# Letting every expert but the first take its place by load: the place table on the GpSimd engine, the sync engine's first landings, and the side work inside the first gate/up product

A Trainium2 kernel in raw Bass, reviewed for correctness before it was run.

## The reference

~~~python
import jax, jax.numpy as jnp
from jax import lax
import numpy as np
D_MODEL = 1024
BATCH = 1
SEQ = 256
DEPTH = 1
CHUNK = 64
Q_BLOCK = 128
DSA_HEADS = 8
DSA_HEAD_DIM = D_MODEL // DSA_HEADS
IDX_HEADS = 8
IDX_DIM = 64
IDX_TOPK_MAX = 256
GLA_HEADS = 4
GLA_DK = D_MODEL // 2 // GLA_HEADS
GLA_DV = D_MODEL // GLA_HEADS
GATE_RANK = 16
GATE_TAU = 16.0
N_EXPERTS = 32
TOP_K = 4
D_FF = D_MODEL
SWIGLU_LIMIT = 7.0
SWIGLU_ALPHA = 1.702
EXPERT_BLOCK = 128
EPS = 1e-6
IN_SIZES = (DSA_HEADS * DSA_HEAD_DIM, DSA_HEADS * DSA_HEAD_DIM, DSA_HEADS * DSA_HEAD_DIM,
            IDX_HEADS * IDX_DIM, IDX_DIM, IDX_HEADS,
            GLA_HEADS * GLA_DK, GLA_HEADS * GLA_DK, GLA_HEADS * GLA_DV, GLA_HEADS * GLA_DV,
            GATE_RANK, D_MODEL, D_MODEL)
IN_WIDTH = sum(IN_SIZES)
kernel_name = 'hybrid_dsa_gla_moe_adaln_block'
def _rmsnorm(x, g):
    xf = x.astype(jnp.float32)
    y = xf * lax.rsqrt(jnp.mean(xf * xf, axis=-1, keepdims=True) + EPS)
    return (y * g.astype(jnp.float32)).astype(x.dtype)
def _dsa(q, k, v, qi, ki, wi):
    B, T, H, dh = q.shape
    topk = min(IDX_TOPK_MAX, T // 4)
    nb = T // Q_BLOCK
    kchunk = jnp.arange(T) // CHUNK
    qi = qi * (IDX_DIM ** -0.5)
    wi = wi * (IDX_HEADS ** -0.5)
    gather = jax.vmap(lambda t, i: t[i])
    def blocks(t):
        return t.reshape((B, nb, Q_BLOCK) + t.shape[2:]).swapaxes(0, 1)
    def one_block(args):
        qb, qib, wb, blk = args
        qchunk = (blk * Q_BLOCK + jnp.arange(Q_BLOCK)) // CHUNK
        vis = kchunk[None, :] <= qchunk[:, None]
        rel = jax.nn.relu(jnp.einsum('bqhd,bsd->bqhs', qib, ki).astype(jnp.float32))
        score = jnp.einsum('bqhs,bqh->bqs', rel, wb.astype(jnp.float32))
        score = jnp.where(vis[None], score, -jnp.inf)
        _, sel = lax.top_k(score, topk)
        sel_vis = kchunk[sel] <= qchunk[None, :, None]
        ks = gather(k, sel)
        vs = gather(v, sel)
        logits = jnp.einsum('bqhd,bqkhd->bqhk', qb, ks).astype(jnp.float32) * (dh ** -0.5)
        logits = jnp.where(sel_vis[:, :, None, :], logits, -jnp.inf)
        p = jax.nn.softmax(logits, axis=-1).astype(vs.dtype)
        return jnp.einsum('bqhk,bqkhd->bqhd', p, vs)
    out = lax.map(one_block, (blocks(q), blocks(qi), blocks(wi), jnp.arange(nb)))
    return out.swapaxes(0, 1).reshape(B, T, H * dh)
def _gla(q, k, v, log_a):
    dtype = v.dtype
    B, T, H, DK = q.shape
    DV = v.shape[-1]
    n = T // CHUNK
    def chunks(t):
        return t.astype(jnp.float32).reshape(B, n, CHUNK, H, t.shape[-1]).transpose(1, 0, 3, 2, 4)
    qc = chunks(q) * (DK ** -0.5)
    kc = chunks(k)
    vc = chunks(v)
    G = jnp.cumsum(chunks(log_a), axis=-2)
    causal = jnp.tril(jnp.ones((CHUNK, CHUNK), dtype=bool))
    def step(S, inp):
        qn, kn, vn, gn = inp
        g_last = gn[:, :, -1:, :]
        qe = qn * jnp.exp(gn)
        A = jnp.einsum('bhid,bhjd->bhij', qe, kn * jnp.exp(-gn))
        A = jnp.where(causal, A, 0.0)
        o = jnp.einsum('bhij,bhjv->bhiv', A, vn) + jnp.einsum('bhid,bhdv->bhiv', qe, S)
        S = S * jnp.exp(g_last).swapaxes(-1, -2) + jnp.einsum('bhjd,bhjv->bhdv', kn * jnp.exp(g_last - gn), vn)
        return S, o
    S0 = jnp.zeros((B, H, DK, DV), jnp.float32)
    _, o = lax.scan(step, S0, (qc, kc, vc, G))
    return o.transpose(1, 0, 3, 2, 4).reshape(B, T, H, DV).astype(dtype)
def _moe(h, router_w, router_b, w_gate_up, b_gate_up, w_down, b_down):
    B, T, D = h.shape
    N = B * T
    xt = h.reshape(N, D)
    logits = (xt @ router_w + router_b).astype(jnp.float32)
    top_v, top_e = lax.top_k(logits, TOP_K)
    wts = jax.nn.softmax(top_v, axis=-1)
    n_assign = N * TOP_K
    flat_e = top_e.reshape(-1)
    order = jnp.argsort(flat_e)
    sorted_e = flat_e[order]
    tok = (order // TOP_K).astype(jnp.int32)
    sorted_w = wts.reshape(-1)[order]
    gs = jnp.bincount(flat_e, length=N_EXPERTS).astype(jnp.int32)
    ps = ((gs + EXPERT_BLOCK - 1) // EXPERT_BLOCK) * EXPERT_BLOCK
    off = jnp.cumsum(gs) - gs
    poff = jnp.cumsum(ps) - ps
    pad_pos = poff[sorted_e] + (jnp.arange(n_assign, dtype=jnp.int32) - off[sorted_e])
    n_blocks = -(-n_assign // EXPERT_BLOCK) + N_EXPERTS
    P = n_blocks * EXPERT_BLOCK
    ptok = jnp.full((P,), N, jnp.int32).at[pad_pos].set(tok)
    pw = jnp.zeros((P,), jnp.float32).at[pad_pos].set(sorted_w)
    blk_e = jnp.minimum(jnp.searchsorted(jnp.cumsum(ps), jnp.arange(n_blocks) * EXPERT_BLOCK, side='right'),
                        N_EXPERTS - 1)
    xpad = jnp.concatenate([xt, jnp.zeros((1, D), xt.dtype)], axis=0)
    xs = xpad[ptok].reshape(n_blocks, EXPERT_BLOCK, D)
    def expert_block(args):
        xb, e = args
        hgu = xb @ w_gate_up[e] + b_gate_up[e]
        gate, up = jnp.split(hgu, 2, axis=-1)
        gate = jnp.minimum(gate, SWIGLU_LIMIT)
        up = jnp.clip(up, -SWIGLU_LIMIT, SWIGLU_LIMIT)
        act = (up + 1.0) * (gate * jax.nn.sigmoid(SWIGLU_ALPHA * gate))
        return act @ w_down[e] + b_down[e]
    ys = lax.map(expert_block, (xs, blk_e)).reshape(P, D)
    out = jax.ops.segment_sum(ys * pw[:, None].astype(ys.dtype), ptok, num_segments=N + 1)[:N]
    return out.reshape(B, T, D)
def _layer(x, c, w_ada, b_ada, norm1_g, w_in, w_gate_lr, b_gate, gla_norm_g, w_branch_a, w_branch_b,
           w_out, norm2_g, router_w, router_b, w_gate_up, b_gate_up, w_down, b_down):
    B, T, _ = x.shape
    mod = (jax.nn.silu(c) @ w_ada + b_ada)[:, None, :]
    sh1, sc1, gt1, sh2, sc2, gt2 = jnp.split(mod, 6, axis=-1)
    h = _rmsnorm(x, norm1_g) * (1.0 + sc1) + sh1
    proj = h @ w_in
    split_pts = np.cumsum(IN_SIZES)[:-1].tolist()
    qa, ka, va, qi, ki, wi, qb, kb, vb, gb, lr, ga, gbm = jnp.split(proj, split_pts, axis=-1)
    def heads(t, nh):
        return t.reshape(B, T, nh, -1)
    ya = _dsa(heads(qa, DSA_HEADS), heads(ka, DSA_HEADS), heads(va, DSA_HEADS),
              heads(qi, IDX_HEADS), ki, wi)
    log_a = jax.nn.log_sigmoid((lr @ w_gate_lr + b_gate).astype(jnp.float32)) / GATE_TAU
    ob = _gla(heads(qb, GLA_HEADS), heads(kb, GLA_HEADS), heads(vb, GLA_HEADS), heads(log_a, GLA_HEADS))
    yb = (_rmsnorm(ob, gla_norm_g) * jax.nn.silu(heads(gb, GLA_HEADS))).reshape(B, T, -1)
    merged = jax.nn.sigmoid(ga) * (ya @ w_branch_a) + jax.nn.sigmoid(gbm) * (yb @ w_branch_b)
    x = x + gt1 * (merged @ w_out)
    h2 = _rmsnorm(x, norm2_g) * (1.0 + sc2) + sh2
    x = x + gt2 * _moe(h2, router_w, router_b, w_gate_up, b_gate_up, w_down, b_down)
    return x
def setup_inputs(seed: int = 0) -> dict:
    key = jax.random.key(seed)
    ks = jax.random.split(key, 24)
    D = D_MODEL
    def nrm(k, shape, scale):
        return jax.random.normal(k, shape, jnp.float32) * scale
    return {
        'x': nrm(ks[0], (BATCH, SEQ, D), 1.0),
        'c': nrm(ks[1], (BATCH, D), 1.0),
        'w_ada': nrm(ks[2], (DEPTH, D, 6 * D), D ** -0.5),
        'b_ada': nrm(ks[3], (DEPTH, 6 * D), 0.02),
        'norm1_g': 1.0 + nrm(ks[4], (DEPTH, D), 0.02),
        'w_in': nrm(ks[5], (DEPTH, D, IN_WIDTH), D ** -0.5),
        'w_gate_lr': nrm(ks[6], (DEPTH, GATE_RANK, GLA_HEADS * GLA_DK), GATE_RANK ** -0.5),
        'b_gate': nrm(ks[7], (DEPTH, GLA_HEADS * GLA_DK), 0.1),
        'gla_norm_g': 1.0 + nrm(ks[8], (DEPTH, GLA_DV), 0.02),
        'w_branch_a': nrm(ks[9], (DEPTH, DSA_HEADS * DSA_HEAD_DIM, D), (DSA_HEADS * DSA_HEAD_DIM) ** -0.5),
        'w_branch_b': nrm(ks[10], (DEPTH, GLA_HEADS * GLA_DV, D), (GLA_HEADS * GLA_DV) ** -0.5),
        'w_out': nrm(ks[11], (DEPTH, D, D), D ** -0.5),
        'norm2_g': 1.0 + nrm(ks[12], (DEPTH, D), 0.02),
        'router_w': nrm(ks[13], (DEPTH, D, N_EXPERTS), D ** -0.5),
        'router_b': nrm(ks[14], (DEPTH, N_EXPERTS), 0.01),
        'w_gate_up': nrm(ks[15], (DEPTH, N_EXPERTS, D, 2 * D_FF), D ** -0.5),
        'b_gate_up': nrm(ks[16], (DEPTH, N_EXPERTS, 2 * D_FF), 0.02),
        'w_down': nrm(ks[17], (DEPTH, N_EXPERTS, D_FF, D), D_FF ** -0.5),
        'b_down': nrm(ks[18], (DEPTH, N_EXPERTS, D), 0.02),
        'final_g': 1.0 + nrm(ks[19], (D,), 0.02),
    }
def reference(x, c, w_ada, b_ada, norm1_g, w_in, w_gate_lr, b_gate, gla_norm_g, w_branch_a, w_branch_b,
              w_out, norm2_g, router_w, router_b, w_gate_up, b_gate_up, w_down, b_down, final_g):
    for l in range(DEPTH):
        x = _layer(x, c, w_ada[l], b_ada[l], norm1_g[l], w_in[l], w_gate_lr[l], b_gate[l], gla_norm_g[l],
                   w_branch_a[l], w_branch_b[l], w_out[l], norm2_g[l], router_w[l], router_b[l],
                   w_gate_up[l], b_gate_up[l], w_down[l], b_down[l])
    return _rmsnorm(x, final_g)
_drawn_inputs = setup_inputs
def setup_inputs(seed=0):
    import zlib
    import numpy as np
    out = dict(_drawn_inputs(seed))
    spreads = {}
    factors = {'gla_norm_g': 3.889,
     'b_gate_up': 6.732,
     'b_down': 8.0,
     'final_g': 7.897,
     'router_b': 3.764}
    for name, (base, spread) in spreads.items():
        noise = np.random.default_rng([zlib.crc32(name.encode()), seed]).standard_normal(out[name].shape)
        drawn = base * np.exp(spread * noise) if base else spread * noise
        out[name] = __import__('jax').numpy.asarray(drawn.astype(out[name].dtype))
    for name, factor in factors.items():
        out[name] = (out[name] * factor).astype(out[name].dtype)
    return out
~~~

## The kernel before

This version passed the check below.

Parts that the change does not touch are left out, as marked.

~~~python
import itertools
import math
from contextlib import ExitStack
import concourse.bass as bass
from concourse import mybir
F32 = mybir.dt.float32
I32 = mybir.dt.int32
BF16 = mybir.dt.bfloat16
ALU = mybir.AluOpType
ACT = mybir.ActivationFunctionType
AX = mybir.AxisListType
ds = bass.ds
P = 128
CHUNK = 64
EPS = 1e-6
IDX_DIM = 64
GATE_TAU = 16.0
TOP_K = 4
LIMIT = 7.0
ALPHA = 1.702
GATE_MOST = LIMIT / (1.0 + math.exp(-ALPHA * LIMIT))
HIDDEN = -1.0e30
GONE = -3.0e38
PAD = -2.0e38
SLOTS = 64
PLAN = (
# ... lines 27 to 44 left out
NUMBER = {name: n for n, (name, _) in enumerate(PLAN)}
TAKER = dict(PLAN)
FIRST = ["ada0", "ada1", "ada2", "colA", "xT0", "xT2", "ada3", "colB", "xT1", "xT3"]
TAKEN = [(name, TAKER[name]) for name in FIRST] + PLAN[10:]
OUT_COUNT = {name: 1 + sum(1 for _, w in TAKEN[:n] if w == who) for n, (name, who) in enumerate(TAKEN)}
PIECES = (
# ... lines 51 to 58 left out
PIECE_NO = {(kind, c): n for n, (kind, c, _) in enumerate(PIECES)}
def hybrid_block(nc, x, c, w_ada, b_ada, norm1_g, w_in, w_gate_lr, b_gate, gla_norm_g, w_branch_a, w_branch_b, w_out,
                 norm2_g, router_w, router_b, w_gate_up, b_gate_up, w_down, b_down, final_g, out):
    _, T, D = x.shape
    TT, KT = T // P, D // P
    H = D // P
    IH = 8
    GH = 4
    DV = D // GH
    NCH = T // CHUNK
    RANK = w_gate_lr.shape[1]
    E = w_gate_up.shape[1]
    MAXB = E + T * TOP_K // SLOTS
# ... lines 72 to 83 left out
    x2_store = nc.dram_tensor("x2_store", [T, D], F32, kind="Internal").ap()
    with ExitStack() as ctx:
        KB = 1024
# ... lines 87 to 89 left out
        def sem(name):
            return ctx.enter_context(nc.semaphore(name))
# ... lines 92 to 97 left out
        G = sb("G", 72, [P, GH * T])
# ... lines 99 to 102 left out
        S = [None, sb("S1", 72, [P, GH * DV]), sb("S2", 84, [P, GH * DV]), sb("S3", 92, [P, GH * DV])]
# ... lines 104 to 107 left out
        AT = sb("AT", 96, [P, 512])
# ... lines 109 to 155 left out
        def small(name, shape, dt=F32):
# ... lines 157 to 160 left out
            m_at[0] += (n * 4 + 31) // 32 * 32 / KB
            assert base + m_at[0] * KB <= 229368
            return t
        params = small("params", [P, 4 * KT + GH])
        ccol, bcol = params[:, 0:KT], params[:, KT:3 * KT]
# ... lines 166 to 200 left out
        ends = [0, MAXB + 1, 2 * (MAXB + 1), 2 * (MAXB + 1) + E, 2 * (MAXB + 1) + 2 * E, 2 * (MAXB + 1) + 2 * E + 1]
        table_e, table_w, table_x, table_used, table_n = (table[0:1, a:b] for a, b in zip(ends, ends[1:]))
        sorts_row = small("sorts_row", [P, E])
        sorts_col = small("sorts_col", [3 * E, 1])
        place_of = small("place_of", [3 * E, E])
        key_row = sb("key_row", 187, [P, E])
        ranks = sb("ranks", 188, [P, TT, E])
# ... lines 208 to 214 left out
        blocks_col, key_col, rank_col, place_col, place16, first_col, first1, end_col = (
            sb(n, 149.375 + i / 32, [3 * E, 1]) for i, n in enumerate(
                ("blocks_col", "key_col", "rank_col", "place_col", "place16", "first_col", "first1", "end_col")))
        expert_no = small("expert_no", [3 * E, 1])
        of_block = small("of_block", [3 * E, MAXB + 1])
        primer = small("primer", [P, 14])
        iota = small("iota", [P, SLOTS])
        warm = small("warm", [P, 2])
        param_rows = sb("param_rows", 144, [4 * KT + GH, P])
        gt2q = sb("gt2q", 149.75, [P, 512])
        pick = sb("pick", 151.75, [P, TT, SLOTS], BF16)
        part = [sb(f"part{i}", at, [P, TT, D], BF16) for i, at in enumerate((120, 124, 190))]
        left = sb("left", 160, [P, TT, D])
        weighed = sb("weighed", 140, [P, D])
# ... lines 229 to 242 left out
        junk2 = sb("junk2", 132, [P, D])
        landing = [sb(f"landing{i}", at, [P, 2, 2048]) for i, at in enumerate((168, 104, 152))]
        fgl = sb("fgl", 168, [P, D])
        bank = [ctx.enter_context(nc.psum_tensor(f"bank{i}", [P, 512], F32)) for i in range(8)]
# ... lines 247 to 272 left out
        unit_landed = [sem(f"unit_landed{n}") for n in range(6)]
        x2_kept, x2_back = sem("x2_kept"), sem("x2_back")
        gu_in = [sem(f"gu_in{j}") for j in range(8)]
        dn_in = [sem(f"dn_in{j}") for j in range(4)]
# ... lines 277 to 279 left out
        bias3_ready = sem("bias3_ready")
        part_ready, left_ready, gate_ready, esel_ready, scaled_act, scaled_dve = (sem(n) for n in ("part_ready", "left_ready", "gate_ready", "esel_ready", "scaled_act", "scaled_dve"))
        sel_ready, gath_full, gx_out, gxT_full, xg_out = (
            sem(n) for n in ("sel_ready", "gath_full", "gx_out", "gxT_full", "xg_out"))
        selw_ready, selwT_full, selw_out = sem("selw_ready"), sem("selwT_full"), sem("selw_out")
        gu_full, gcl_ready, ucl_ready, sig_ready, gs_ready, act_ready = (
            sem(n) for n in ("gu_full", "gcl_ready", "ucl_ready", "sig_ready", "gs_ready", "act_ready"))
        actT_full, actT_out, y_full, y_out, sc_full = (
            sem(n) for n in ("actT_full", "actT_out", "y_full", "y_out", "sc_full"))
        numbers_ready, zrow_ready = sem("numbers_ready"), sem("zrow_ready")
        iota_ready, add_done, last_full = sem("iota_ready"), sem("add_done"), sem("last_full")
        fss_ready, fvar_ready, froot_ready, rs_ready, stored = (
            sem(n) for n in ("fss_ready", "fvar_ready", "froot_ready", "rs_ready", "stored"))
        def tile(name):
            return bank[NUMBER[name] % 8]
        def wait_tile(eng, name):
            eng.wait_ge(tile_full, NUMBER[name] + 1)
        def wait_read(eng, name):
            if name.startswith("sum"):
                eng.wait_ge(modq_ready, int(name[3:]) + 1)
            else:
                wait_tile(eng, name)
        def wait_out(eng, name):
            eng.wait_ge(out_act if TAKER[name] == "A" else out_dve, OUT_COUNT[name])
        class Steps:
            def __init__(self, eng, own):
                self.eng, self.own, self.count, self.last = eng, own, {}, None
            def __call__(self, ins, signal=None):
# ... lines 308 to 310 left out
                self.last = (signal, self.count[signal.name])
            def settle(self):
                self.eng.wait_ge(*self.last)
        block = ctx.enter_context(nc.Block())
        @block.sync
        def _(sp):
            def load_expert_piece(e, j):
# ... lines 318 to 320 left out
                else:
                    i = j - 8
                    w = w_down[0, e, (i // 2) * 4 * P:(i // 2 + 1) * 4 * P, :].rearrange("(p r) n -> p r n", r=4)
                    sp.dma_start(dn_slot[i][:], w[:, 2 * (i % 2):2 * (i % 2) + 2, :]).then_inc(dn_in[i], 16)
            def land(e, n):
                w, rows, r = ((w_gate_up, slice(n * 2 * P, (n + 1) * 2 * P), 2) if n < 4 else
                              (w_down, slice((n - 4) * 4 * P, (n - 3) * 4 * P), 4))
                src = w[0, e, rows, :] if isinstance(e, int) else w[0, ds(e, 1), rows, :].rearrange("a p n -> (a p) n")
                sp.dma_start(landing[n % 3][:].rearrange("p a n -> p (a n)"),
                             src.rearrange("(p r) n -> p (r n)", r=r)).then_inc(unit_landed[n], 16)
            for n, (kind, i, last) in enumerate(PIECES):
                if n >= NP2:
                    wait_read(sp, PIECES[n - NP2][2])
                sp.dma_start(piece[n % NP2][:], piece_source(kind, i)).then_inc(piece_in[n % NP2], 16)
                if n == 3:
                    sp.dma_start(wsm[:, :, 0:96], columns(w_in, col["ki"], 96)).then_inc(wsm_in, 16)
                    sp.dma_start(wsm[:, :, 96:P], columns(w_in, col["lr"], 32)).then_inc(wsm_in, 16)
                if n == 4:
                    sp.dma_start(wgl[:], w_gate_lr[0]).then_inc(wgl_in, 16)
                if n == 7:
                    sp.dma_start(gng[:], gla_norm_g[0:1, :].to_broadcast([P, DV])).then_inc(late_in, 16)
                    sp.dma_start(wr[:], router_w[0].rearrange("(k p) n -> p k n", p=P)).then_inc(late_in, 16)
                    sp.dma_start(rb[:], router_b[0:1, :]).then_inc(late_in, 16)
                if kind in ("wa", "wb"):
                    wait_tile(sp, "o3")
                    load_expert_piece(0, 8 + 2 * (kind == "wb") + i)
            for j in range(8):
                user = [last for n, (_, _, last) in enumerate(PIECES) if n % NP2 == j // 2][-1]
                wait_read(sp, user)
                load_expert_piece(0, j)
            second_unit_in_place = [gu_in[1], gu_in[3], gu_in[5], gu_in[7], dn_in[1], dn_in[3]]
            for t in range(TT):
                sp.wait_ge(x2_ready, 2 * t + 2)
                sp.dma_start(x2_store[t * P:(t + 1) * P, :], xs[:, t, :]).then_inc(x2_kept, 16)
            sp.wait_ge(h2_ready, 4)
            sp.wait_ge(gate_ready, 3)
            land(1, 0)
            sp.wait_ge(x2_kept, 32)
            sp.wait_ge(gath_full, 1)
            sp.wait_ge(part_ready, 3 * TT)
            sp.wait_ge(left_ready, 2 * TT)
            land(1, 1)
            land(1, 2)
            def expert_at(place):
                return sp.value_load(table_x[0:1, ds(place, 1)], min_val=0, max_val=E - 1)
            def land_rest(place):
                expert = expert_at(place)
                for n in range(3, 6):
                    sp.wait_ge(second_unit_in_place[n - 3], 16 * place + 16)
                    land(expert, n)
            sp.wait_ge(tables_ready, 1)
            with sp.Fori(1, E - 1) as place:
                land_rest(place)
                expert = expert_at(sp.snap(place + 1))
                for n in range(3):
                    sp.wait_ge(second_unit_in_place[n + 3], 16 * place + 16)
                    land(expert, n)
            land_rest(E - 1)
            sp.wait_ge(second_unit_in_place[3], 16 * E)
            sp.dma_start(fgl[:], final_g.rearrange("(a n) -> a n", a=1).to_broadcast([P, D])).then_inc(fg_in, 16)
            sp.wait_ge(second_unit_in_place[4], 16 * E)
            sp.dma_start(xs[:], x2_store.rearrange("(t p) n -> p t n", p=P)).then_inc(x2_back, 16)
            for t in range(TT):
                for q in range(2):
                    cols_ = slice(512 * q, 512 * q + 512)
                    sp.wait_ge(scaled_dve if t else scaled_act, q + 1)
                    sp.dma_start(out[0, t * P:(t + 1) * P, cols_], final[:, t, cols_]).then_inc(stored, 16)
            sp.wait_ge(stored, 32 * TT)
        @block.gpsimd
        def _(pool):
            step = Steps(pool, pool_step)
            step(nc.gpsimd.memset(ident[:], 0.0))
            step(nc.gpsimd.memset(ones[:], 1.0))
            step(nc.gpsimd.memset(inv32[:], 1.0 / 32))
            step(nc.gpsimd.memset(stack[:], 0.0))
            step(nc.gpsimd.iota(iota[:], [[1, SLOTS]], base=0, channel_multiplier=0, allow_small_or_imprecise_dtypes=True))
            step.settle()
            step(nc.gpsimd.affine_select(out=ident[:], in_=ident[:], compare_op=ALU.not_equal, fill=1.0, base=0,
                                         pattern=[[-1, P]], channel_multiplier=1))
            for q in range(4):
                v = stack[32 * q:32 * q + 32, :]
                step.settle()
                step(nc.gpsimd.affine_select(out=v, in_=v, compare_op=ALU.not_equal, fill=1.0, base=0,
                                             pattern=[[-1, 32]], channel_multiplier=1))
            step.settle()
            step(nc.gpsimd.affine_select(out=before[:], in_=ones[:], compare_op=ALU.is_gt, fill=0.0, base=0,
                                         pattern=[[1, P]], channel_multiplier=-1))
            step(nc.gpsimd.memset(reset[:], 1.0))
            step.settle()
            step(nc.gpsimd.memset(reset[:].rearrange("p (c i) -> p c i", i=CHUNK)[:, :, 0:1], 0.0), consts_ready)
            wait_out(pool, "AT")
            for half in range(2):
                v = AT[64 * half:64 * half + 64, :].rearrange("p (c i) -> p c i", i=CHUNK)
                step(nc.gpsimd.affine_select(out=v, in_=v, compare_op=ALU.is_ge, fill=0.0, base=0,
                                             pattern=[[0, 2 * GH], [1, CHUNK]], channel_multiplier=-1), at_masked)
            wait_tile(pool, "ya3")
            pool.dma_start(sc2g[:], norm2_g[0:1, :].to_broadcast([P, D])).then_inc(g2_in, 16)
            for part, dst in ((2, gt1), (3, sh2), (5, gt2), (4, fgb)):
                pool.dma_start(dst[:], b_ada[0:1, part * D:(part + 1) * D].to_broadcast([P, D])).then_inc(brow_in, 16)
            wait_tile(pool, "yT3")
            for i in range(3):
                pool.dma_start(bgu[E * i:E * (i + 1), :], b_gate_up[0]).then_inc(bgu_in, 16)
            for i in range(4):
                pool.dma_start(bd[E * i:E * (i + 1), :], b_down[0]).then_inc(bd_in, 16)
            wait_out(pool, "ab5")
            step(nc.gpsimd.iota(steps8[:], [[SLOTS, T // SLOTS]], base=0, channel_multiplier=0,
                                allow_small_or_imprecise_dtypes=True))
            step.settle()
            step(nc.gpsimd.memset(steps8[:, 0:1], -1.0))
            for i in range(3):
                step(nc.gpsimd.iota(expert_no[E * i:E * (i + 1), :], [[0, 1]], base=0, channel_multiplier=1,
                                    allow_small_or_imprecise_dtypes=True))
                step.settle()
            step(nc.gpsimd.memset(sorts_row[:], float(SLOTS)))
            step(nc.gpsimd.memset(sorts_col[:], float(SLOTS)))
            step.settle()
            step(nc.gpsimd.memset(sorts_row[:, 0:2], 0.0))
            for i in range(3):
                step.settle()
                step(nc.gpsimd.memset(sorts_col[E * i:E * i + 2, :], 0.0))
            for i, first in enumerate((6, 3, 5, 2, 7, 4)):
                step.settle()
                step(nc.gpsimd.iota(place_of[:, 5 * i:5 * i + 5], [[6, 5]], base=first, channel_multiplier=0,
                                    allow_small_or_imprecise_dtypes=True))
            step.settle()
            step(nc.gpsimd.iota(place_of[:, 30:32], [[1, 2]], base=0, channel_multiplier=0,
                                allow_small_or_imprecise_dtypes=True), numbers_ready)
            wait_out(pool, "ab7")
            pool.wait_ge(bias3_ready, 1)
            for q in range(2):
                step.settle()
                step(nc.gpsimd.tensor_copy(gt2q[64 * q:64 * q + 64, :], gt2[64 * q:64 * q + 64, 512 * q:512 * q + 512]), gate_ready)
            pool.wait_ge(bd_in, 64)
            step.settle()
            step(nc.gpsimd.tensor_tensor(bd[:], bd[:], gt2[:], ALU.mult), gate_ready)
            pool.wait_ge(tables_ready, 1)
            with pool.Fori(1, E) as e:
                free = pool.value_load(table_used[0:1, ds(e, 1)], min_val=1, max_val=MAXB + 1)
                for j in range(12):
                    place, there, used = ((gu_slot[j][:], gu_in[j], gu_used[j]) if j < 8 else
                                          (dn_slot[j - 8][:].rearrange("p r n -> p (r n)"), dn_in[j - 8], (dn_used + [y_full])[j - 8]))
                    pool.wait_ge(unit_landed[j // 2], 16 * e)
                    pool.wait_ge(used, free)
                    nc.gpsimd.tensor_copy(place, landing[j // 2 % 3][:, j % 2, :]).then_inc(there, 16)
        @block.scalar
        def _(act):
            step = Steps(act, act_step)
            A = nc.scalar.activation
            act.dma_start(param_rows[0:KT, :], c[0].rearrange("(k p) -> k p", p=P)).then_inc(param_in, 16)
            act.dma_start(param_rows[KT:3 * KT, :], b_ada[0, 0:2 * D].rearrange("(k p) -> k p", p=P)).then_inc(param_in, 16)
            act.dma_start(param_rows[3 * KT:4 * KT, :], norm1_g[0].rearrange("(k p) -> k p", p=P)).then_inc(param_in, 16)
            act.dma_start(param_rows[4 * KT:4 * KT + GH, :], b_gate[0].rearrange("(h p) -> h p", p=P)).then_inc(param_in, 16)
            act.dma_start(xs[:], x[0].rearrange("(t p) n -> p t n", p=P)).then_inc(x_in, 16)
            def take(name, *ops):
                wait_tile(act, name)
                for n, (o, i, f, kw) in enumerate(ops):
                    ins = A(o, i, f, **kw)
                    if n == len(ops) - 1:
                        step(ins, out_act)
                    else:
                        step(ins)
            act.wait_ge(param_full, 1)
            step(A(params[:], bank[7][:, 0:4 * KT + GH], ACT.Copy), param_out)
            step.settle()
            step(A(csig[:], ccol, ACT.Sigmoid), csig_ready)
            act.wait_ge(x_in, 16)
# ... lines 487 to 503 left out
            for i in range(2):
                take(f"z{i}", *[(z[:, (2 * i + j) * T:(2 * i + j + 1) * T], tile(f"z{i}")[:, j * T:(j + 1) * T], ACT.Identity,
                                 dict(bias=bg[:, 2 * i + j:2 * i + j + 1])) for j in range(2)])
            step.settle()
            step(A(softp[:], z[:], ACT.Abs))
            step.settle()
            step(A(softp[:], softp[:], ACT.Exp, scale=-1.0))
            step.settle()
            step(A(softp[:], softp[:], ACT.Ln, bias=1.0), softp_ready)
            def take_qk(dst, kind, i):
# ... lines 514 to 518 left out
            take_qk(qaT, "qa", 1)
            for n, name in enumerate(["sx0", "sx1", "sy0", "sy1", "sy2", "sy3"]):
                if n >= 2:
                    act.wait_ge(rel_used, n - 1)
# ... lines 523 to 578 left out
            for i in range(4):
                wait_tile(act, f"o{i}")
                for j in range(2):
                    step(A(ojunk[:], tile(f"o{i}")[:, j * DV:(j + 1) * DV], ACT.Square,
                           accum_out=sq[:, 2 * i + j:2 * i + j + 1]), oss_ready)
                    step.settle()
            act.wait_ge(ovar_ready, 1)
            step(A(root[:], sqe[:], ACT.Sqrt), oroot_ready)
# ... lines 587 to 605 left out
            def square_sum(t, cc):
                act.wait_ge(x2_ready, 2 * t + cc + 1)
                step.settle()
                step(A(junk[:, 0:512], xs[:, t, 512 * cc:512 * cc + 512], ACT.Square, accum_out=sq[:, 2 * cc + t:2 * cc + t + 1]),
                     x2ss_ready)
# ... lines 611 to 628 left out
            for t in range(TT):
                act.wait_ge(rneg_ready, t + 1)
                step(A(eexp[:, t, :], lg[:, t, 0:E], ACT.Exp, bias=nr8[:, t:t + 1]), rexp_ready)
            act.wait_ge(gath_full, 1)
            step(A(gx[:], x_bank[:], ACT.Copy), gx_out)
            act.wait_ge(gxT_full, 1)
            step(A(xg[:].rearrange("p j s -> p (j s)"), x_bank[:], ACT.Copy), xg_out)
            act.wait_ge(gate_ready, 3)
            for i in range(3):
                for t in range(TT):
                    if i > 0:
                        act.wait_ge(left_ready, TT * (i - 1) + t + 1)
                    step(A(part[i][:, t, :], (left if i else h2)[:, t, :], ACT.Copy), part_ready)
            act.wait_ge(wt_full, 1)
            A(wT[:], x_bank[:, 0:P], ACT.Copy).then_inc(wt_out, 1)
            act.wait_ge(tables_ready, 1)
            nb = act.value_load(table_n, min_val=E, max_val=MAXB)
            def act_block(g1_, g2_):
                act.wait_ge(gu_full, g1_)
                A(sig[:], gu_bank[0][:], ACT.Sigmoid, scale=ALPHA).then_inc(sig_ready, 1)
                if g2_ is not None:
                    act.wait_ge(gath_full, g2_)
                    A(gx[:], x_bank[:], ACT.Copy).then_inc(gx_out, 1)
                act.wait_ge(actT_full, g1_)
# ... lines 653 to 676 left out
        def _(dve):
            V = nc.vector
            step = Steps(dve, dve_step)
            def chain(ins, signal=None):
                step(ins, signal)
                step.settle()
            def inverse_root(n, count, seen, var_ready, root_ready, first=0, done=None):
                c_ = slice(first, first + n)
                dve.wait_ge(*seen)
                chain(V.tensor_scalar(sqe[:, c_], sq[:, c_], 1.0 / count, EPS, ALU.mult, ALU.add), var_ready)
                dve.wait_ge(root_ready, 1 if n > 1 else first + 1)
                chain(V.reciprocal(rt_a[:, c_], root[:, c_]))
                chain(V.tensor_tensor(rt_b[:, c_], rt_a[:, c_], rt_a[:, c_], ALU.mult))
# ... lines 690 to 783 left out
            def logits(g):
# ... lines 785 to 791 left out
                L = prob[g % 4][:].rearrange("p (h s) -> p h s", h=n)
# ... lines 793 to 926 left out
            step(V.memset(zrow[:], 0.0), zrow_ready)
            dve.wait_ge(numbers_ready, 1)
            step(V.tensor_scalar(esel[:], ones[0:3 * E, 0:SLOTS], expert_no[:], None, ALU.is_gt), esel_ready)
            step(V.memset(lg[:, :, E:E + TOP_K], PAD))
# ... lines 931 to 1000 left out
            def subtract_part(i):
                for t in range(TT):
                    dve.wait_ge(part_ready, TT * i + t + 1)
                    if i:
                        dve.wait_ge(left_ready, TT)
                    step(V.tensor_tensor(left[:, t, :], (left if i else h2)[:, t, :], part[i][:, t, :], ALU.subtract), left_ready)
            dve.wait_ge(gath_full, 1)
            subtract_part(0)
            for t in range(TT):
# ... lines 1010 to 1027 left out
            with dve.Fori(0, dve.snap(nb - 1)) as g:
                g1_ = dve.snap(g + 1)
                e = dve.value_load(table_e[0:1, ds(g + 1, 1)], min_val=0, max_val=E - 1)
                dve.wait_ge(gath_full, g1_)
                dve.wait_ge(selw_ready, g1_)
                V.tensor_scalar(iota[:], iota[:], float(SLOTS), None, ALU.add).then_inc(iota_ready, 1)
                dve.wait_ge(iota_ready, g1_)
                select(e)
                activation(g1_)
                dve.wait_ge(selwT_full, g1_)
                V.tensor_scalar(esel[:], ones[0:3 * E, 0:SLOTS], of_block[:, ds(g + 1, 1)], None, ALU.mult).then_inc(esel_ready, 1)
                select_weights(e)
                scale_y(dve.snap(g + 2))
# ... lines 1041 to 1060 left out
        def _(pe):
            M = nc.tensor.matmul
# ... lines 1063 to 1184 left out
            for m, h in itertools.product(range(NCH // 2), range(GH)):
                for n in (2 * m, 2 * m + 1):
                    r = 64 * (n % 2)
                    a = (h * 2 + n // 2) * CHUNK
                    ins = M(ps[r:r + 64, a:a + CHUNK], ke[:, h, n * CHUNK:(n + 1) * CHUNK], qe[:, h, n * CHUNK:(n + 1) * CHUNK],
                            start=True, stop=True)
            full(ins)
            by_feature("ka", 1, hT)
            by_token("vb", 0, hT)
            by_token("vb", 1, hT)
            def state_half(n, half):
# ... lines 1196 to 1198 left out
                for j in range(2):
                    h = 2 * half + j
                    yield M(ps[:, j * DV:(j + 1) * DV], kdt[r:r + 64, t, h * P:(h + 1) * P], vb[r:r + 64, t, h * DV:(h + 1) * DV],
                            start=True, stop=True)
            wait_out(pe, "vb3")
            for half in range(2):
# ... lines 1205 to 1217 left out
            def logit_products(g):
# ... lines 1219 to 1221 left out
                else:
                    t, w, heads = 1, T, range(2 * (g - 2), 2 * (g - 2) + 2)
                for j, h in enumerate(heads):
                    ins = M(ps[:, j * w:(j + 1) * w], qaT[:, h, t * P:(t + 1) * P], kaT[:, h, 0:w], start=True, stop=True)
                full(ins)
            def prob_transposes(g):
# ... lines 1228 to 1232 left out
            def attend(i):
                ps = begin(f"ya{i}")
                t, half = divmod(i, 2)
                if t == 0:
                    wait_out(pe, f"pt{i}")
                    for j in range(4):
                        h = 4 * half + j
                        ins = M(ps[:, j * P:(j + 1) * P], va[:, 0, h * P:(h + 1) * P], probT[i][:, j * P:(j + 1) * P],
                                start=True, stop=True)
                else:
                    wait_out(pe, f"pt{3 + 2 * half}")
# ... lines 1244 to 1268 left out
            for i in range(4):
                t, half = divmod(i, 2)
                ps = begin(f"o{i}")
                for j in range(2):
                    h = 2 * half + j
                    vcols = slice(h * DV, (h + 1) * DV)
                    for n in (2 * t, 2 * t + 1):
                        r = 64 * (n % 2)
                        a = (h * 2 + n // 2) * CHUNK
                        ins = M(ps[r:r + 64, j * DV:(j + 1) * DV], AT[r:r + 64, a:a + CHUNK], vb[r:r + 64, t, vcols],
                                start=True, stop=(n == 0))
                    for n in (2 * t, 2 * t + 1):
                        r = 64 * (n % 2)
                        if n > 0:
                            ins = M(ps[r:r + 64, j * DV:(j + 1) * DV], qe[:, h, n * CHUNK:(n + 1) * CHUNK], S[n][:, vcols],
                                    start=False, stop=True)
                full(ins)
            attend(2)
            attend(3)
            def add_parts(r):
                ps = begin(f"ab{r}")
                pe.wait_ge(modq_ready, r + 1)
                full(M(ps[:], ones[:], modq[r % 2][:], start=True, stop=True))
            by_feature("ga", 0, hT)
            by_feature("ga", 1, hT)
# ... lines 1294 to 1316 left out
            for t in range(TT):
# ... lines 1318 to 1328 left out
                ps = begin(f"rl{t}")
                M(ps[:, 0:E], ones[0:1, :], rb[:], start=True, stop=False)
                wait_out(pe, f"rp{t}")
                full(M(ps[:, 0:E], rpart[:, t * P:(t + 1) * P], stack[:], start=False, stop=True))
            ps = begin("rt")
            keep_busy(ps, 5)
            pe.wait_ge(chosen_ready, 1)
            M(ps[:, 0:E], before[:], chosen[:, 0, 0, :], start=True, stop=True)
            M(ps[:, E:3 * E], ones[:], chosen[:, 0, 0:2, :], start=True, stop=False)
            pe.wait_ge(chosen_ready, 2)
            M(ps[:, E:2 * E], before[:], chosen[:, 1, 0, :], start=False, stop=False)
            M(ps[:, 2 * E:3 * E], ones[:], chosen[:, 1, 0, :], start=False, stop=True)
            for t in range(TT):
                ins = M(ps[0:3 * E, 3 * E:3 * E + 1], chosen[:, t, :, :].rearrange("p c e -> p (c e)"), ones[:, 0:1],
                        start=(t == 0), stop=(t == TT - 1))
            full(ins)
            def gather(into):
                for t in range(TT):
                    for q in range(2):
                        ins = M(into[64 * q:64 * q + 64, :], sel[:, t, :], h2[:, t, 512 * q:512 * q + 512],
                                start=(t == 0), stop=(t == TT - 1))
                ins.then_inc(gath_full, 1)
            def gather_transposes(into):
                for j in range(4):
# ... lines 1353 to 1360 left out
            for t in range(TT):
                for q in range(2):
                    M(sum_bank[t][q][:], zrow[0:1, 0:P], zrow[:], start=True, stop=False)
            ps = begin("br")
            pe.wait_ge(ranks_ready, 1)
            full(M(ps[0:3 * E, 0:E], blocks_w[:], by_rank[:], start=True, stop=True))
            pe.wait_ge(gx_out, 1)
            gather_transposes(x_bank)
            def block_tables():
                ps = begin("te")
                pe.wait_ge(places_ready, 1)
                for (a, b), which, rows in zip(zip(ends, ends[1:]), (expert_no, place16, expert_no, first1, blocks_col),
                                               (of_block, of_block, by_place, by_place, ones)):
                    M(ps[0:1, a:b], which[0:E, :], rows[0:E, 0:b - a], start=True, stop=True)
                full(M(ps[:, 256:256 + E], first_w[:], ident[0:E, 0:E], start=True, stop=True))
            def weight_transposes():
                pe.wait_ge(wts_ready, TT)
                nc.tensor.transpose(x_bank[:, 0:P], wts4[:].rearrange("p t q e -> p (t q e)"), ident[:]).then_inc(wt_full, 1)
            def scatter(t, last=False):
                for q in range(2):
                    ins = M(sum_bank[t][q][:], selwT[64 * q:64 * q + 64, t * P:(t + 1) * P], ysb[64 * q:64 * q + 64, :],
                            start=False, stop=last)
                return ins
            def bias_rows():
                for i in range(4):
                    t, q = divmod(i, 2)
                    M(sum_bank[t][q][:], wT[E * i:E * (i + 1), :], bd[E * i:E * (i + 1), 512 * q:512 * q + 512], start=False, stop=False,
                      tile_position=(E * i, 0))
            def gate_up(landed, g1_, beside=()):
                pe.wait_ge(xg_out, g1_)
                pe.wait_ge(esel_ready, g1_)
                pe.wait_ge(selw_out, g1_)
                for k in range(KT):
                    pe.wait_ge(gu_in[k], landed)
                    for u in range(2):
                        for q in range(2):
                            cols_ = slice(1024 * u + 512 * q, 1024 * u + 512 * q + 512)
                            ins = M(gu_bank[u][64 * q:64 * q + 64, :], xg[:, k % 4, 64 * (k // 4):64 * (k // 4) + 64],
                                    gu_slot[k][:, cols_], start=(k == 0), stop=(k == KT - 1))
                    ins.then_inc(gu_used[k] if k < KT - 1 else gu_full, 1)
                    if k == 0:
                        for u in range(2):
                            for q in range(2):
                                cols_ = slice(1024 * u + 512 * q, 1024 * u + 512 * q + 512)
                                M(gu_bank[u][64 * q:64 * q + 64, :], esel[:], bias3[:, cols_], start=False, stop=False)
                    if 1 <= k <= len(beside):
                        beside[k - 1]()
            def next_rows(g2_):
                pe.wait_ge(sel_ready, g2_)
                sources = [(t, i) for t in range(TT) for i in range(3)]
                for t, i in sources:
                    for q in range(2):
                        ins = M(x_bank[64 * q:64 * q + 64, :], pick[:, t, :], part[i][:, t, 512 * q:512 * q + 512],
                                start=(t == 0 and i == 0), stop=(t == TT - 1 and i == 2))
                        if t == 0 and i == 0 and q == 0:
                            ins.then_inc(gu_used[KT - 1], 1)
                ins.then_inc(gath_full, 1)
            def down(landed, g1_, g2_):
                pe.wait_ge(y_out, g1_)
                scatter(0)
                pe.wait_ge(gs_ready, g1_)
                pe.wait_ge(selw_ready, g1_)
                for t in range(TT):
                    ins = nc.tensor.transpose(gu_bank[0][:, t * P:(t + 1) * P], selw[:, t, :, :].rearrange("p a s -> p (a s)"), ident[:])
                ins.then_inc(selwT_full, 1)
                pe.wait_ge(act_ready, g1_)
                for j in range(4):
                    ins = nc.tensor.transpose(a_bank[:, j * P:(j + 1) * P], act_t[:].rearrange("p (m r) -> p r m", r=4)[:, j, :], ident[:])
                ins.then_inc(actT_full, 1)
                if g2_ is not None:
                    pe.wait_ge(gx_out, g2_)
                    gather_transposes(x_bank)
                scatter(1).then_inc(sc_full, 1)
                if g2_ is None:
                    bias_rows()
                pe.wait_ge(actT_out, g1_)
                for f in range(KT):
                    if f % 2 == 0:
                        pe.wait_ge(dn_in[f // 2], landed)
                    for q in range(2):
                        ins = M(a_bank[64 * q:64 * q + 64, :], actT[:, f % 4, 64 * (f // 4):64 * (f // 4) + 64],
                                dn_slot[f // 2][:, f % 2, 512 * q:512 * q + 512], start=(f == 0), stop=(f == KT - 1))
                    if f % 2 == 1:
# ... lines 1444 to 1446 left out
            pe.wait_ge(tables_ready, 1)
            nb = pe.value_load(table_n, min_val=E, max_val=MAXB)
            pe.wait_ge(part_ready, 3 * TT)
            wait_out(pe, "te")
            wait_out(pe, "rt")
            pe.wait_ge(wt_out, 1)
            pe.wait_ge(gate_ready, 3)
            with pe.Fori(0, pe.snap(nb - 1)) as g:
                g1_ = pe.snap(g + 1)
                g2_ = pe.snap(g + 2)
                landed = pe.value_load(table_w[0:1, ds(g, 1)], min_val=16, max_val=16 * E)
                next_rows(g2_)
                down(landed, g1_, g2_)
                landed_next = pe.value_load(table_w[0:1, ds(g + 1, 1)], min_val=16, max_val=16 * E)
                gate_up(landed_next, g2_)
            down(16 * E, nb, None)
            pe.wait_ge(selw_out, pe.snap(nb + 1))
            pe.wait_ge(y_out, pe.snap(nb + 1))
            scatter(0, last=True).then_inc(last_full, 1)
            scatter(1, last=True).then_inc(last_full, 1)
_INS = ['x', 'c', 'w_ada', 'b_ada', 'norm1_g', 'w_in', 'w_gate_lr', 'b_gate', 'gla_norm_g', 'w_branch_a', 'w_branch_b',
        'w_out', 'norm2_g', 'router_w', 'router_b', 'w_gate_up', 'b_gate_up', 'w_down', 'b_down', 'final_g']
def kernel(**inputs):
# ... lines 1470 to 1474 left out
    for name in _INS:
        a = np.ascontiguousarray(inputs[name])
        arrays[f"in_{name}"] = a
        args.append(nc.dram_tensor(f"in_{name}", a.shape, mybir.dt.from_np(a.dtype), kind="ExternalInput").ap())
    out = nc.dram_tensor("out_0", inputs['x'].shape, F32, kind="ExternalOutput").ap()
    hybrid_block(nc, *args, out)
    r = run_bass_kernel_spmd(nc, [arrays], core_ids=[0])
    return r.results[0]["out_0"]
~~~

## The change

Only expert 0 keeps a fixed place, because its weights are loaded before routing is known. Expert 1 joins the experts sorted by block count, so the rank-to-place table gains a sixth entry for places 1, 7, …, 31 and the sync engine reads the expert of place 1 from `table_x`. Its weight landings therefore start after the tables are ready. To make the tables available sooner, the side jobs of the first `gate_up` run one weight slice earlier.

~~~diff
--- before.py
+++ after.py
@@ -353,23 +353,24 @@
                 sp.wait_ge(x2_ready, 2 * t + 2)
                 sp.dma_start(x2_store[t * P:(t + 1) * P, :], xs[:, t, :]).then_inc(x2_kept, 16)
             sp.wait_ge(h2_ready, 4)
             sp.wait_ge(gate_ready, 3)
-            land(1, 0)
-            sp.wait_ge(x2_kept, 32)
-            sp.wait_ge(gath_full, 1)
-            sp.wait_ge(part_ready, 3 * TT)
-            sp.wait_ge(left_ready, 2 * TT)
-            land(1, 1)
-            land(1, 2)
             def expert_at(place):
-                return sp.value_load(table_x[0:1, ds(place, 1)], min_val=0, max_val=E - 1)
+                return sp.value_load(table_x[0:1, place:place + 1] if isinstance(place, int) else table_x[0:1, ds(place, 1)], min_val=0, max_val=E - 1)
             def land_rest(place):
                 expert = expert_at(place)
                 for n in range(3, 6):
                     sp.wait_ge(second_unit_in_place[n - 3], 16 * place + 16)
                     land(expert, n)
             sp.wait_ge(tables_ready, 1)
+            second = expert_at(1)
+            land(second, 0)
+            sp.wait_ge(x2_kept, 32)
+            sp.wait_ge(gath_full, 1)
+            sp.wait_ge(part_ready, 3 * TT)
+            sp.wait_ge(left_ready, 2 * TT)
+            land(second, 1)
+            land(second, 2)
             with sp.Fori(1, E - 1) as place:
                 land_rest(place)
                 expert = expert_at(sp.snap(place + 1))
                 for n in range(3):
@@ -433,19 +434,19 @@
                 step.settle()
             step(nc.gpsimd.memset(sorts_row[:], float(SLOTS)))
             step(nc.gpsimd.memset(sorts_col[:], float(SLOTS)))
             step.settle()
-            step(nc.gpsimd.memset(sorts_row[:, 0:2], 0.0))
+            step(nc.gpsimd.memset(sorts_row[:, 0:1], 0.0))
             for i in range(3):
                 step.settle()
-                step(nc.gpsimd.memset(sorts_col[E * i:E * i + 2, :], 0.0))
-            for i, first in enumerate((6, 3, 5, 2, 7, 4)):
+                step(nc.gpsimd.memset(sorts_col[E * i:E * i + 1, :], 0.0))
+            step(nc.gpsimd.iota(place_of[:, 30:32], [[1, 2]], base=0, channel_multiplier=0, allow_small_or_imprecise_dtypes=True))
+            at = 0
+            for first, n in ((6, 5), (3, 5), (5, 5), (2, 5), (1, 6), (4, 5), (0, 1)):
                 step.settle()
-                step(nc.gpsimd.iota(place_of[:, 5 * i:5 * i + 5], [[6, 5]], base=first, channel_multiplier=0,
-                                    allow_small_or_imprecise_dtypes=True))
-            step.settle()
-            step(nc.gpsimd.iota(place_of[:, 30:32], [[1, 2]], base=0, channel_multiplier=0,
-                                allow_small_or_imprecise_dtypes=True), numbers_ready)
+                step(nc.gpsimd.iota(place_of[:, at:at + n], [[6, n]], base=first, channel_multiplier=0,
+                                    allow_small_or_imprecise_dtypes=True), numbers_ready if first == 0 else None)
+                at += n
             wait_out(pool, "ab7")
             pool.wait_ge(bias3_ready, 1)
             for q in range(2):
                 step.settle()
@@ -1402,10 +1403,10 @@
                         for u in range(2):
                             for q in range(2):
                                 cols_ = slice(1024 * u + 512 * q, 1024 * u + 512 * q + 512)
                                 M(gu_bank[u][64 * q:64 * q + 64, :], esel[:], bias3[:, cols_], start=False, stop=False)
-                    if 1 <= k <= len(beside):
-                        beside[k - 1]()
+                    if k < len(beside):
+                        beside[k]()
             def next_rows(g2_):
                 pe.wait_ge(sel_ready, g2_)
                 sources = [(t, i) for t in range(TT) for i in range(3)]
                 for t, i in sources:
~~~

## The check

The check is the build for the chip, then a run in the instruction-level simulator with its race detector on. The run must end, and the outputs must be finite and agree with the reference within bounds. The ways it can end:

A. it passes
B. a data race: two accesses to the same memory (SBUF, PSUM or DRAM) that nothing orders, a PSUM bank conflict among them
C. a semaphore race: a wait that different increments can meet, or an increment or clear that is not ordered with a wait and can change what the wait sees
D. deadlock or hang: instructions wait on each other for ever, whether the build finds the cycle, the simulator stops, or the run times out
E. NaN or inf turns up in an output or on the way
F. wrong values: finite, but they differ from the reference by more than the check allows
G. a read of memory that was never written or still holds another tile's data, or an access out of bounds
H. the build refuses the kernel: no space, an operand or instruction that the hardware rules do not allow, or a check of the builder such as low-precision accumulation
I. the chip stops the program with an error

## The review, before the run

**Place table.** Expert 0 is loaded statically and must land on place 0.
- The old `place_of[:, 30:32]` held 0 and 1 for the two experts whose sort factor was zero, so zero-factor experts take the last ranks. With only `sorts_row[:, 0:1]` and `sorts_col[E * i:E * i + 1, :]` cleared, expert 0 alone should take rank 31.
- The seven runs have lengths 5, 5, 5, 5, 6, 5, 1, which sum to 32.
- Their values are 6..30, 3..27, 5..29, 2..26, 1..31 and 4..28, all in steps of 6, then 0. Each of 0..31 appears exactly once.
- `at` goes 0, 5, 10, 15, 20, 26, 31, so column 31 holds 0, as needed.
- Row and column factors are cleared alike in all three replicas, at start partitions 0, 32 and 64.

**The leftover iota.** `iota(place_of[:, 30:32], [[1, 2]], ...)` still runs, now before the loop. Column 30 is rewritten by the (4, 5) run and column 31 by the (0, 1) run. `step.settle()` opens every trip, so both rewrites are ordered after it. The first settle waits for a `pool_step` count that includes both this iota and the unsettled memset before it.

**`numbers_ready`.** It is passed only where `first == 0`, the last of the seven, so it rises once. The settle before that write has waited for all earlier ones. The DVE waits for 1, as before. The one extra `pool_step` increment is counted by `Steps` itself.

**Sync engine.** `sp.wait_ge(tables_ready, 1)` precedes `expert_at(1)`, so the read of `table_x[0:1, 1:2]` is ordered after the table write. `land(second, n)` uses the same `ds(e, 1)` address form that the loop already uses, and the integer branch of `expert_at` is a plain slice.

**Landing buffers.**
- `landing0` at 168 KB is now written later, still after `h2_ready` and `gate_ready`.
- `landing1` and `landing2` keep their waits on `x2_kept`, `gath_full`, `part_ready` 6 and `left_ready` 4. The last two matter because `left` (160 to 168) lies under `landing2` (152 to 168).
- Each `unit_landed[n]` still gets one 16 per place. GpSimd waits for `16 * e`, and `land_rest(place)` waits for `16 * place + 16`; for place 1 that is 32, the initial load plus one copy.

**Cycle through the tables.** The sync engine now holds back unit 0 until the tables exist. `unit_landed` is waited on only by GpSimd, inside its loop after its own `tables_ready` wait. Nothing visible that leads to the tables waits for this landing, so no cycle closes.

**PE side work.** `beside[k]` now runs after slice k, where it used to follow slice k+1.
- `block_tables` may block on `places_ready` before slice 1. Of the slices' own increments, only `gu_used[1]` and later ones and `gu_full` are held back. The visible waiters on `gu_used` are in the GpSimd loop, after the tables. `gu_full` followed these jobs in the old order too.
- `weight_transposes` overwrites `x_bank[:, 0:P]`. `gate_up` opens with `pe.wait_ge(xg_out, g1_)`, so ScalarE has already drained that bank.
- The open groups in `gu_bank` are started for both halves and both quadrant pairs at k = 0, and the bias products follow before the side job. Bank assignments are unchanged.
- Loop calls pass an empty `beside`, so `k < 0` never holds.

**Consumers of the new order.** `table_w`, `table_e`, `table_used` and `esel` (through `of_block`) are already indexed by place or block. The initial `esel`, `1 > expert_no`, selects expert 0 alone. The last block still belongs to place 31, so `down(16 * E, nb, None)` holds. Changed expert order only reorders float32 sums.

**Least trusted place.** The key and rank arithmetic is not shown. If a sorted expert's key could fall below expert 0's, another expert would take place 0 and use the wrong weights. `steps8` starts at -1 and `table_n` has minimum E, so every expert appears to have at least one block. A sorted key is then at least 64 less a tie-break of at most 31, above expert 0's. Expert 1 is treated exactly as experts 2 to 31 already were.

Chances: A 90%, B 2%, C 1%, D 2%, E 0.5%, F 3%, G 0.5%, H 0.5%, I 0.5%.

Forecast: A

## The result

The version failed with a data race.

~~~text
RaceCondition: Serialization hazard (Pool instruction with Q7 core 0 writing SBUF partitions 64-79 then Pool instruction with Q7 core 4 writing SBUF partitions 64-79): the earlier instruction is Pool instruction #43 and engine Pool is only synchronized with Pool instructions through #42 when the current instruction issues; two Q7 cores both reading, or both writing, the same 16 SBUF partitions at the same time can corrupt data and hang the Pool engine (seen on trn2 hardware). Make the Pool engine wait for the earlier instruction's completion before it issues the current one.
Earlier instruction:
I-553 :  PL Memset wait:S[pool_step]>=22 out=[dt.float32@sorts_col_179_set+64:[[1, 1], [1, 1]]] mode=Const constant=0  update:S[pool_step]++1
Current instruction:
I-554 :  PL Iota out=[dt.float32@place_of_180_set+30:[[32, 96], [1, 2]]] pattern=[[1, 2]] base=0 channel_multiplier=0  update:S[pool_step]++1
~~~

## The repair

A later version passed the same check. Against the failing version:

~~~diff
--- before.py
+++ after.py
@@ -433,19 +433,18 @@
                                     allow_small_or_imprecise_dtypes=True))
                 step.settle()
             step(nc.gpsimd.memset(sorts_row[:], float(SLOTS)))
             step(nc.gpsimd.memset(sorts_col[:], float(SLOTS)))
             step.settle()
             step(nc.gpsimd.memset(sorts_row[:, 0:1], 0.0))
             for i in range(3):
                 step.settle()
                 step(nc.gpsimd.memset(sorts_col[E * i:E * i + 1, :], 0.0))
-            step(nc.gpsimd.iota(place_of[:, 30:32], [[1, 2]], base=0, channel_multiplier=0, allow_small_or_imprecise_dtypes=True))
             at = 0
             for first, n in ((6, 5), (3, 5), (5, 5), (2, 5), (1, 6), (4, 5), (0, 1)):
                 step.settle()
                 step(nc.gpsimd.iota(place_of[:, at:at + n], [[6, n]], base=first, channel_multiplier=0,
                                     allow_small_or_imprecise_dtypes=True), numbers_ready if first == 0 else None)
                 at += n
             wait_out(pool, "ab7")
             pool.wait_ge(bias3_ready, 1)
             for q in range(2):
~~~

## Why

**The lines.** The third trip of the clearing loop and the new instruction behind it make the fault:

- `step(nc.gpsimd.memset(sorts_col[E * i:E * i + 1, :], 0.0))` with i = 2 starts at partition E * 2 = 64 and writes one partition.
- `step(nc.gpsimd.iota(place_of[:, 30:32], [[1, 2]], base=0, ...))` covers 96 partitions from partition 0, and no `step.settle()` stands between the two.

**Which trip.** The count confirms it, taking an unsignalled `step` as one `pool_step` increment, which the printed `update:S[pool_step]++1` shows.

- The constants at the start of the engine's program make 12. The last `reset` memset signals `consts_ready` and the two `AT` selects signal `at_masked`, so they do not count.
- `steps8` adds 2, which gives 14, and the three `expert_no` iotas give 17.
- The two `float(SLOTS)` memsets give 19, and the `sorts_row[:, 0:1]` memset gives 20.
- The clearing memsets are numbers 21, 22 and 23. The settle before the third waits for 22, which is the printed `wait:S[pool_step]>=22`. The printed output `sorts_col_179_set+64` agrees.

**The arithmetic of the cores.** Each Q7 core serves 16 partitions.

- The iota starts at partition 0, so partitions 64 to 79 fall to core 4.
- The memset starts at partition 64, and the message gives that same group to core 0. The checker therefore deals out cores from an instruction's start partition.

The two instructions write different tensors, and the message speaks of partitions, not of shared bytes. It forbids two cores both writing, or both reading, one 16-partition group at the same time.

**Why nothing orders them.** The iota carries no wait. Pool is synchronised only through #42, by the settle in front of the memset, and the memset itself is #43. Issue order on one engine does not hold the iota back: the Trainium skill's GPSIMD Engine Reference says consecutive Pool instructions are no barrier between the Q7 cores.

**Before the change.** The clearing loop was followed directly by the run loop, whose body opens with `step.settle()`. The first full-height iota therefore waited for the memset at partition 64. In the old code the `place_of[:, 30:32]` iota came last and had its own settle. The change moved it to the front and left that settle behind.

**The repair.** It deletes that one line. The instruction after the third memset is then the run loop's first iota, behind `step.settle()`, which waits for that memset's completion.

This is a cure, because the unordered pair no longer exists. Nothing is lost with the line. The run lengths put `at` at 0, 5, 10, 15, 20, 26 and 31, so column 30 is rewritten by the (4, 5) run and column 31 by the (0, 1) run.

Keeping the iota and putting a `step.settle()` in front of it should also order the pair, as the message advises (not run).

**What is unrelated.** The following stay unchanged in the version that passed:

- the narrowed clears and the seven runs;
- `numbers_ready` on the last run;
- the sync engine's `second = expert_at(1)`;
- the landings after `tables_ready`;
- the shift to `beside[k]`.

**Not settled.** The failing run stopped at this pair, so it does not show what values that version would have produced. No run shows the pair's effect on a chip.

## On a chip

Possibly: the tool message says two Q7 cores writing the same 16 partitions at the same time "can corrupt data and hang the Pool engine (seen on trn2 hardware)". The GPSIMD page of the Trainium skill supports the missing order between cores, but what it reports as measured is a stale read, so the harm from two writes rests on the message alone. No chip run of this kernel is shown.

## The review in hindsight

The review looked straight at the pair: "The first settle waits for a `pool_step` count that includes both this iota and the unsettled memset before it." It used that settle to order the later rewrites after both instructions, and never asked what orders the iota after the memset. It took for granted that two Pool instructions on different tensors need no order between them.

It also had the other half in hand, having noted the replicas' "start partitions 0, 32 and 64", without asking which cores serve those partitions.

The surrounding code shows the rule. In the version before the change, the `stack` selects at `32 * q`, the `expert_no` iotas at `E * i`, the `sorts_col` clears at `E * i` and the `gt2q` copies at `64 * q` all have a settle on each side wherever the start partition is not 0. Other adjacent steps without a settle, such as the two `float(SLOTS)` memsets, both start at partition 0. The second `AT` select starts at partition 64 with no settle in front, but it shares no partitions with the first, and waits on other engines' work (`ya3`, `yT3`, `ab5`) stand between it and the next step. The new iota follows an offset-start instruction whose partition it also covers, with neither a settle nor any other wait between.

The finding that columns 30 and 31 are both rewritten was right and marked the iota as dead. The place-table arithmetic and the landing order also stand, since the repaired version keeps them and passes. The least-trust verdict went to the key arithmetic, which the repair leaves untouched in a version that passes.

## What to carry to other kernels

When a GpSimd instruction is moved or added, compare its start partition with that of each earlier GpSimd instruction whose completion has not yet been waited for, beginning with the one just before it, even when the two touch different tensors. When a line is moved in a hand-synchronised sequence, check that the wait in front of it moves too, and delete a write whose every element is overwritten before anything reads it.
